# A change to a kernel

A Trainium2 kernel in Tile. Each change is traced through the code before it is run; then its result is given, and at the end why.

## The inputs

From the reference program:

~~~python
D_MODEL = 1024
BATCH = 1
SEQ = 1024
DEPTH = 2
GROUP_WIDTH = D_MODEL // 2
D_MIX = 3 * GROUP_WIDTH
BLOCK = 128
RMS_EPS = 1e-6
NEG_INF = -1e30
MLA_HEADS = 8
MLA_NOPE_DIM = 64
MLA_ROPE_DIM = 32
MLA_QK_DIM = MLA_NOPE_DIM + MLA_ROPE_DIM
MLA_V_DIM = 64
MLA_Q_LORA = 256
MLA_KV_LORA = 128
ROPE_THETA = 10000.0
CONV_DIM = GROUP_WIDTH
CONV_WIDTH = 3
SWA_HEADS = 8
SWA_KV_HEADS = 2
SWA_GROUP = SWA_HEADS // SWA_KV_HEADS
SWA_HEAD_DIM = 64
SWA_WINDOW = 128
IN_SPLITS = (
    MLA_Q_LORA, MLA_KV_LORA, MLA_ROPE_DIM, GROUP_WIDTH,
    CONV_DIM, CONV_DIM, CONV_DIM, GROUP_WIDTH,
    SWA_HEADS * SWA_HEAD_DIM, SWA_KV_HEADS * SWA_HEAD_DIM,
    SWA_KV_HEADS * SWA_HEAD_DIM, GROUP_WIDTH,
)
IN_COLS = sum(IN_SPLITS)
kernel_name = "hymba_mla_shortconv_swa_hybrid"
_drawn_inputs = setup_inputs
def setup_inputs(seed: int = 0) -> dict:
    key = jax.random.key(seed)
    ks = jax.random.split(key, 14)
    f32 = jnp.float32
    def nrm(k, shape, scale):
        return jax.random.normal(k, shape, f32) * scale
    def gain(k, n):
        return 1.0 + 0.02 * jax.random.normal(k, (DEPTH, n), f32)
    return {
        "x": jax.random.normal(ks[0], (BATCH, SEQ, D_MODEL), f32),
        "norm_g": gain(ks[1], D_MODEL),
        "w_in": nrm(ks[2], (DEPTH, D_MODEL, IN_COLS), D_MODEL ** -0.5),
        "mla_q_a_norm": gain(ks[3], MLA_Q_LORA),
        "mla_w_qb": nrm(ks[4], (DEPTH, MLA_Q_LORA, MLA_HEADS * MLA_QK_DIM), MLA_Q_LORA ** -0.5),
        "mla_kv_a_norm": gain(ks[5], MLA_KV_LORA),
        "mla_w_kvb": nrm(ks[6], (DEPTH, MLA_KV_LORA, MLA_HEADS * (MLA_NOPE_DIM + MLA_V_DIM)), MLA_KV_LORA ** -0.5),
        "mla_q_norm": gain(ks[7], MLA_QK_DIM),
        "mla_k_norm": gain(ks[8], MLA_QK_DIM),
        "conv_w": nrm(ks[9], (DEPTH, CONV_WIDTH, CONV_DIM), CONV_WIDTH ** -0.5),
        "swa_q_norm": gain(ks[10], SWA_HEAD_DIM),
        "swa_k_norm": gain(ks[11], SWA_HEAD_DIM),
        "swa_sinks": nrm(ks[12], (DEPTH, SWA_HEADS), 0.5),
        "w_out": nrm(ks[13], (DEPTH, D_MIX, D_MODEL), D_MIX ** -0.5),
    }
def setup_inputs(seed=0):
    import zlib
    import numpy as np
    out = dict(_drawn_inputs(seed))
    spreads = {}
    factors = {'norm_g': 2.693,
     'mla_q_a_norm': 8.0,
     'mla_kv_a_norm': 8.0,
     'mla_q_norm': 8.0,
     'mla_k_norm': 8.0,
     'swa_q_norm': 8.0,
     'swa_k_norm': 8.0,
     'swa_sinks': 200.0}
    for name, (base, spread) in spreads.items():
        noise = np.random.default_rng([zlib.crc32(name.encode()), seed]).standard_normal(out[name].shape)
        drawn = base * np.exp(spread * noise) if base else spread * noise
        out[name] = __import__('jax').numpy.asarray(drawn.astype(out[name].dtype))
    for name, factor in factors.items():
        out[name] = (out[name] * factor).astype(out[name].dtype)
    return out
~~~

## The kernel

This version passes the check below. Parts that the changes do not touch are left out, as marked.

~~~python
from contextlib import ExitStack
import numpy as np
import concourse.bass as bass
import concourse.tile as tile
from concourse import mybir
from concourse._compat import with_exitstack
from concourse.masks import make_identity
F32 = mybir.dt.float32
FR = mybir.dt.float32r
BF16 = mybir.dt.bfloat16
AF = mybir.ActivationFunctionType
ALU = mybir.AluOpType
AX = mybir.AxisListType
PSUM = bass.MemoryType.PSUM
DRAM = bass.MemoryType.DRAM
P = 128
S = 1024
D = 1024
NT = S // P
EPS = 1e-6
NEG = -1e30
QL, KL, RD = 256, 128, 32
GW = 512
H = 8
ND, VD, QK = 64, 64, 96
HALF = RD // 2
O_QL = 0
O_KL = QL
O_KR = QL + KL
O_GM = O_KR + RD
O_CH = O_GM + GW
O_CB = O_CH + GW
O_CC = O_CB + GW
O_GC = O_CC + GW
O_SQ = O_GC + GW
O_SK = O_SQ + GW
O_SV = O_SK + 128
O_GS = O_SV + 128
WMAX = 320
NG = 91
def f32(ap):
    return ap.bitcast(F32)
@with_exitstack
def trunk(ctx, tc, x, norm_g, w_in, w_qb, w_kvb, w_out, c_gain, c_rope, c_idb, c_ali, out):
# ... lines 45 to 47 left out
    def phase_pool(name, bufs=1):
        cm = tc.tile_pool(name=name, bufs=bufs, reuse_waits="tile")
        return cm, cm.__enter__()
    def close(cm):
        cm.__exit__(None, None, None)
    const = ctx.enter_context(tc.tile_pool(name="const", bufs=1))
    small = ctx.enter_context(tc.tile_pool(name="small", bufs=4))
    wp = ctx.enter_context(tc.tile_pool(name="wp", bufs=2))
    big = ctx.enter_context(tc.tile_pool(name="big", bufs=8))
    dram = ctx.enter_context(tc.tile_pool(name="dram", bufs=1, space=DRAM))
    ps = ctx.enter_context(tc.tile_pool(name="ps", bufs=2, space=PSUM))
    def a16(name, dt):
        return big.tile([P, 4096], dt, name=name, tag="A16")
    def ps_s():
        return ps.tile([P, 1024], F32, name="ps_s", tag="S")
    def ps_t():
        return ps.tile([P, 512], F32, name="ps_t", tag="T")
    def ps_g():
        return ps.tile([P, 512], F32, name="ps_g", tag="G")
    idn = const.tile([P, P], F32, name="idn")
    make_identity(nc, idn)
    half = const.tile([P, 8], F32, name="half")
    v.memset(half, -0.5)
    gains = const.tile([P, depth, NG], F32, name="gains")
    def load_gains():
        nc.sync.dma_start(out=gains, in_=c_gain)
        v.tensor_scalar(out=sqg, in0=sqg, scalar1=0.125, scalar2=None, op0=ALU.mult)
# ... lines 75 to 83 left out
    krg = gains[:, :, 59:91].rearrange("p l (a h) -> p l a h", a=2)
    x1p = dram.tile([S, D], F32, name="x1p")
    xmid = dram.tile([S, D], F32, name="xmid")
    def load_w(parts, K):
        W = sum(p.shape[2] for p in parts)
        hi = wp.tile([P, 8 * WMAX], FR, name="whi", tag="hi")[:, :K * W].rearrange("p (k w) -> p k w", k=K)
        lo = wp.tile([P, 8 * WMAX], FR, name="wlo", tag="lo")[:, :K * W].rearrange("p (k w) -> p k w", k=K)
        st = K // 4
        for k in range(0, K, st):
            raw = wp.tile([P, 2 * WMAX], F32, name="wraw", tag="raw", bufs=3)
            raw = raw[:, :st * W].rearrange("p (k w) -> p k w", k=st)
            off = 0
            for p in parts:
                w = p.shape[2]
                nc.sync.dma_start(out=raw[:, :, off:off + w], in_=p[:, k:k + st, :])
                off += w
            v.tensor_copy(hi[:, k:k + st], raw)
            g.tensor_tensor(out=lo[:, k:k + st], in0=raw, in1=f32(hi[:, k:k + st]), op=ALU.subtract)
        return hi, lo
    def mm3(o, pairs):
        n = len(pairs)
        for i, (lh, ll, rh, rl) in enumerate(pairs):
            pe.matmul(o, lhsT=lh, rhs=rh, start=(i == 0), stop=False)
            pe.matmul(o, lhsT=lh, rhs=rl, start=False, stop=False)
            pe.matmul(o, lhsT=ll, rhs=rh, start=False, stop=(i == n - 1))
    def rsqrt(name, ss, w, scale, eps):
        g.tensor_scalar(out=ss, in0=ss, scalar1=scale, scalar2=eps, op0=ALU.mult, op1=ALU.add)
        r = small.tile([P, w], F32, name=name)
        g.tensor_tensor(out=r, in0=ss, in1=half[:, 0:w], op=ALU.pow)
        return r
    def load_gain(l, sp):
        gb = sp.tile([P, D], F32, name="gb", tag="gb")
        nc.sync.dma_start(out=gb, in_=norm_g[l:l + 1, :].broadcast_to([P, D]))
        return gb
    def norm_rows(x1, gb, h):
        ss = small.tile([P, 1], F32, name="nss")
        s.activation(out=h, in_=x1, func=AF.Square, accum_out=ss)
        r = rsqrt("nr", ss, 1, 1.0 / D, EPS)
        v.scalar_tensor_tensor(out=h, in0=x1, scalar=r, in1=gb, op0=ALU.mult, op1=ALU.mult)
    def trans_rows(h, t, xT):
        tp = ps_s()
        for k in range(8):
            pe.transpose(tp[:, k * P:(k + 1) * P], h[:, k * P:(k + 1) * P], idn)
        tv = tp.rearrange("p (k q) -> p k q", k=8)
        hf, c = t // 4, (t % 4) * P
        if hf not in xT:
            xT[hf] = tuple(a16(n, FR).rearrange("p (k q) -> p k q", k=8) for n in ("xh", "xl"))
        xh, xl = xT[hf]
        s.copy(out=xh[:, :, c:c + P], in_=tv)
        v.tensor_tensor(out=xl[:, :, c:c + P], in0=tv, in1=f32(xh[:, :, c:c + P]), op=ALU.subtract)
    xT = {}
    hx = a16("hx", F32).rearrange("p (b d) -> p b d", b=4)
    c0, sp0 = phase_pool("ld0")
    x0 = {}
    def load_x0(t):
        x0[t] = sp0.tile([P, D], F32, name="x0", tag="x0", bufs=3)
        nc.sync.dma_start(out=x0[t], in_=x[0, t * P:(t + 1) * P, :])
    load_x0(0)
    gb = load_gain(0, sp0)
    load_x0(1)
    for t in range(NT):
        if t + 2 < NT:
            load_x0(t + 2)
        norm_rows(x0[t], gb, hx[:, t % 4])
        if t:
            trans_rows(hx[:, (t - 1) % 4], t - 1, xT)
    pending = [lambda: trans_rows(hx[:, (NT - 1) % 4], NT - 1, xT), lambda: close(c0)]
    for l in range(depth):
        win = w_in[l].rearrange("(k p) c -> p k c", p=P)
        wout = w_out[l].rearrange("(k p) c -> p k c", p=P)
        xin = x[0] if l == 0 else xmid
        xout = out[0] if l == depth - 1 else xmid
        def xblk(t):
            (xh, xl), c = xT[t // 4], (t % 4) * P
            return [(xh[:, k, c:c + P], xl[:, k, c:c + P]) for k in range(8)]
        def group_mm(t, w, W):
            o = ps_g()[:, :W]
            mm3(o, [(a, b, w[0][:, k], w[1][:, k]) for k, (a, b) in enumerate(xblk(t))])
            return o
        def chan_mm(w, c, hf):
            o = ps_g()
            mm3(o, [(w[0][:, k, c:c + P], w[1][:, k, c:c + P], xT[hf][0][:, k], xT[hf][1][:, k]) for k in range(8)])
            return o
        latf = a16("lat", F32)
        lat = latf[:, :NT * 384].rearrange("p (t c) -> p t c", t=NT)
        kr = latf[:, NT * 384:NT * 416].rearrange("p (t c) -> p t c", t=NT)
        sy = a16("sy", FR)
        vst = sy[:, 0:2048].rearrange("p (t a b d) -> p t a b d", t=NT, a=2, b=2)
        pts = sy[:, 2048:4096].rearrange("p (b a q) -> p b a q", b=2, a=2)
        p1 = p1_cm = None
        def latent(o, n, dst):
            sq = small.tile([P, WMAX], F32, name="psq", tag="psq", bufs=1)
            ss = small.tile([P, 1], F32, name="lss")
            s.activation(out=sq[:, :n], in_=o[:, :n], func=AF.Square, accum_out=ss)
            r = rsqrt("lr", ss, 1, 1.0 / n, EPS)
            v.tensor_scalar(out=dst, in0=o[:, :n], scalar1=r, scalar2=None, op0=ALU.mult)
        def unit_b(t, w):
            o = group_mm(t, w, 256)
            latent(o, KL, lat[:, t, QL:])
            ov = o[:, KL:256].rearrange("p (a d) -> p a d", a=2)
            s.copy(out=vst[:, t, :, 0, :], in_=ov)
            v.tensor_tensor(out=vst[:, t, :, 1, :], in0=ov, in1=f32(vst[:, t, :, 0, :]), op=ALU.subtract)
        def unit_a(t, w):
            o = group_mm(t, w, QL + RD)
            latent(o, QL, lat[:, t, :QL])
            s.copy(out=kr[:, t, :], in_=o[:, QL:])
        def load_c(kv):
            return load_w([win[:, :, O_SQ + kv * 256:O_SQ + kv * 256 + 256],
                           win[:, :, O_SK + kv * 64:O_SK + kv * 64 + 64]], 8)
        wb = load_w([win[:, :, O_KL:O_KL + KL], win[:, :, O_SV:O_SV + 128]], 8)
        if l == 0:
            load_gains()
        for t in range(NT):
            unit_b(t, wb)
            if t == 2:
                wc = load_c(0)
            if t >= 2 and pending:
                pending.pop(0)()
        while pending:
            pending.pop(0)()
        p1_cm, p1 = phase_pool(f"p1{l}")
        ali = p1.tile([P, H, 2 * P], BF16, name="ali")
        nc.sync.dma_start(out=ali, in_=c_ali)
        sx = a16("sx", FR)
        kst = sx[:, 0:2 * 9 * P].rearrange("p (a q) -> p a q", a=2)
        qst = sx[:, 2304:2304 + 1024].rearrange("p (b q) -> p b q", b=2)
# ... lines 210 to 212 left out
        def swa_a(kv, t, w):
            o = group_mm(t, w, WMAX)
            sq = small.tile([P, WMAX], F32, name="psq", tag="psq", bufs=1)
            s.activation(out=sq, in_=o, func=AF.Square)
            ss = small.tile([P, 5], F32, name="sss")
            v.tensor_reduce(out=ss, in_=sq.rearrange("p (h d) -> p h d", h=5), axis=AX.X, op=ALU.add)
            r = rsqrt("sr", ss, 5, 1.0 / 64, EPS)
            qn = p1.tile([P, 5, 2, 64], F32, name="qn", tag="qn", bufs=2)
            v.tensor_tensor(
                out=qn,
                in0=o.rearrange("p (h o d) -> p h o d", h=5, o=1).broadcast_to([P, 5, 2, 64]),
                in1=r.rearrange("p (h o u) -> p h o u", o=1, u=1).broadcast_to([P, 5, 2, 64]),
                op=ALU.mult)
            wq[kv, t] = qn.rearrange("p h o d -> p (h o d)")
        def swa_b(kv, t):
# ... lines 228 to 243 left out
            m = small.tile([P, 4], F32, name="sm")
            nm = small.tile([P, 4], F32, name="snm")
            ls = small.tile([P, 4], F32, name="sls")
            es = small.tile([P, 4], F32, name="ses")
            ri = small.tile([P, 4], F32, name="sri")
            pr = p1.tile([P, 4, 256], F32, name="pr", tag="pr", bufs=2)
# ... lines 250 to 271 left out
        def swa_d(kv, t):
            pr = wprob.pop((kv, t))
            blks = (0, 1) if t else (1,)
            for blk in blks:
                tp = ps_t()
                for h in range(4):
                    pe.transpose(tp[:, h * P:(h + 1) * P], pr[:, h, blk * P:(blk + 1) * P], idn)
                s.copy(out=pts[:, blk, 0], in_=tp)
                v.tensor_tensor(out=pts[:, blk, 1], in0=tp, in1=f32(pts[:, blk, 0]), op=ALU.subtract)
            av = ps_g()
            for blk in blks:
                vs = vst[:, t - 1 + blk, kv].rearrange("p b d -> p (b d)")
                for a in range(2):
                    pe.matmul(av, lhsT=vs, rhs=pts[:, blk, a], start=(blk == blks[0] and a == 0),
                              stop=(blk == 1 and a == 1))
            tmp = p1.tile([P, 2, P], F32, name="otmp", tag="otmp", bufs=2)
            a4 = av.rearrange("p (k e q) -> p k e q", k=2, e=2)
            s.copy(out=tmp[0:64], in_=a4[64:128, :, 0, :])
            s.copy(out=tmp[64:128], in_=a4[0:64, :, 1, :])
            for e in range(2):
                rr = slice(e * 64, e * 64 + 64)
                v.tensor_tensor(out=osw[rr, 2 * kv:2 * kv + 2, t * P:(t + 1) * P],
                                in0=a4[rr, :, e, :], in1=tmp[rr], op=ALU.add)
        uu = {}
        def unit_u(j, w, c, hf):
            o = chan_mm(w, c, hf)
            if c == 0:
                ch = p1.tile([P, 512], F32, name="ch", tag="gt", bufs=2)
                s.copy(out=ch, in_=o)
                uu[j, hf] = ch
                return
            if j not in uu:
                uu[j] = p1.tile([P, S + 2], F32, name="u", tag="u")
                g.memset(uu[j][:, 0:2], 0.0)
            v.tensor_tensor(out=uu[j][:, 2 + hf * 512:2 + hf * 512 + 512], in0=o, in1=uu.pop((j, hf)), op=ALU.mult)
        def load_u(j):
            return load_w([win[:, :, O_CH + j * P:O_CH + (j + 1) * P], win[:, :, O_CC + j * P:O_CC + (j + 1) * P]], 8)
        wa = load_w([win[:, :, O_QL:O_QL + QL], win[:, :, O_KR:O_KR + RD]], 8)
        steps = [(kv, t) for kv in range(2) for t in range(NT)]
        for i in range(len(steps) + 2):
            if 1 <= i <= len(steps):
                swa_b(*steps[i - 1])
            if i < len(steps):
                swa_a(*steps[i], wc)
            if i < NT:
                unit_a(i, wa)
            if i == NT - 1:
                wc = load_c(1)
                wu = load_u(0)
            if i >= len(steps) - 3 and i < len(steps) + 1:
                c = i - (len(steps) - 3)
                unit_u(0, wu, c % 2 * P, c // 2)
            if i >= 2:
                swa_d(*steps[i - 2])
        ycv = a16("ycv", F32).rearrange("p (k q) -> p k q", k=4)
        def silu_to(dst, o, mul):
            if not mul:
                s.activation(out=dst, in_=o, func=AF.Silu)
                return
            gt = p1.tile([P, 512], F32, name="gt", tag="gt", bufs=2)
            s.activation(out=gt, in_=o, func=AF.Silu)
            g.tensor_tensor(out=dst, in0=dst, in1=gt, op=ALU.mult)
# ... lines 334 to 363 left out
        at_cm, at = phase_pool(f"at{l}")
        y12 = []
        def split_y(hf):
            yh = a16("yh", FR).rearrange("p (k q) -> p k q", k=8)
            yl = a16("yl", FR).rearrange("p (k q) -> p k q", k=8)
            for k in range(8):
                src = (ycv if k < 4 else osw)[:, k % 4, hf * 512:hf * 512 + 512]
                s.copy(out=yh[:, k], in_=src)
                (g if k % 4 == 3 else v).tensor_tensor(out=yl[:, k], in0=src, in1=f32(yh[:, k]), op=ALU.subtract)
            y12.append((yh, yl))
        def unit_o(qd, t, w):
            rs, cs = slice(t * P, (t + 1) * P), slice(qd * 256, qd * 256 + 256)
            xr = at.tile([P, 256], F32, name="xr", tag="atmp", bufs=3)
            nc.sync.dma_start(out=xr, in_=xin[rs, cs])
            o = ps_g()[:, :256]
            (yh, yl), c = y12[t // 4], (t % 4) * P
            mm3(o, [(yh[:, k, c:c + P], yl[:, k, c:c + P], w[0][:, k], w[1][:, k]) for k in range(8)])
            v.tensor_tensor(out=xr, in0=o, in1=xr, op=ALU.add)
            nc.sync.dma_start(out=x1p[rs, cs], in_=xr)
        def load_o(qd):
            return load_w([wout[:, 4:12, qd * 256:qd * 256 + 256]], 8)
        wo = load_o(0)
        split_y(0)
# ... lines 387 to 390 left out
        pd = [t[:, 3072:4096].rearrange("p (a q) -> p a q", a=2) for t in (lhf, llf)]
        def lat_t(k, hf):
            gn = kag[:, l:l + 1] if k == 2 else qag[:, l, k:k + 1]
            tp = ps_t()
# ... lines 395 to 400 left out
        krr = at.tile([P, NT, 2, HALF], F32, name="krr", tag="krr")
        krs = at.tile([P, NT], F32, name="krs", tag="krs")
        idb = at.tile([P, 2 * P], BF16, name="idb", tag="idb")
        nc.sync.dma_start(out=idb, in_=c_idb)
        def rope_k():
            t1 = at.tile([P, S], F32, name="rt", tag="pt", bufs=3)
            t2 = at.tile([P, S], F32, name="rab", tag="pt", bufs=3)
# ... lines 408 to 416 left out
            v.tensor_scalar(out=krs, in0=krs, scalar1=QK * EPS, scalar2=None, op0=ALU.add)
        def rope_tab(tab, cs, gain):
            for i in range(2):
                for hh in range(2):
                    g.tensor_tensor(out=tab[:, :, i, hh, :], in0=cs[:, :, i],
                                    in1=gain[:, l:l + 1, hh, :].broadcast_to([P, NT, HALF]), op=ALU.mult)
        def rotate(out4, in4, cos4, sin4, a, b):
            g.tensor_tensor(out=a, in0=in4, in1=cos4, op=ALU.mult)
            g.tensor_tensor(out=b, in0=in4, in1=sin4, op=ALU.mult)
            g.tensor_tensor(out=out4[:, :, 0], in0=a[:, :, 0], in1=b[:, :, 1], op=ALU.subtract)
            g.tensor_tensor(out=out4[:, :, 1], in0=a[:, :, 1], in1=b[:, :, 0], op=ALU.add)
        def at_alloc():
            A = {}
            f = a16("qst", F32)
            A["q"] = f[:, :3072].rearrange("p (t h d) -> p t h d", t=NT, h=4)
            A["qt"] = f[:, 3072:3584].rearrange("p (t i a h) -> p t i a h", t=NT, i=2, a=2)
            A["cs"] = f[:, 3584:3840].rearrange("p (t i h) -> p t i h", t=NT, i=2)
            A["sc"] = f[:, 3968:4032].rearrange("p (g t h) -> p g t h", g=2, t=NT)
            nc.sync.dma_start(out=A["cs"], in_=c_rope.rearrange("(t p) a h -> p t a h", p=P))
            rope_tab(A["qt"], A["cs"], qrg)
            A["vs"] = a16("vs", FR).rearrange("p (r t h b d) -> p r t h b d", r=2, t=NT, h=2, b=2)
            return A
        kts, kns, qhl, ctr = {}, {}, {}, [0]
        def load_qkv():
            qkh = wp.tile([P, 8 * WMAX], FR, name="whi", tag="hi")
            qkl = wp.tile([P, 8 * WMAX], FR, name="wlo", tag="lo")
            wq = w_qb[l].rearrange("(k p) c -> p k c", p=P)
            for a, n, src in ((1536, 512, w_kvb[l][:, 0:512]), (2048, 512, w_kvb[l][:, 512:1024]),
                              (0, 384, wq[:, 0, 0:384]), (768, 384, wq[:, 1, 0:384]),
                              (384, 384, wq[:, 0, 384:768]), (1152, 384, wq[:, 1, 384:768])):
                raw = wp.tile([P, 2 * WMAX], F32, name="wraw", tag="raw", bufs=3)[:, :n]
# ... lines 448 to 451 left out
        def k1(hp, t):
            if hp not in kts:
                kts[hp] = a16("kt", FR).rearrange("p (b h q) -> p b h q", b=2, h=2)
            ts = slice(t * P, (t + 1) * P)
            c0 = 1536 + hp * 256
            o = ps_g()[:, :256]
            mm3(o, [(lh[:, 2, ts], ll[:, 2, ts], wqk[0][:, c0:c0 + 256], wqk[1][:, c0:c0 + 256])])
            o4 = o.rearrange("p (h d) -> p h d", h=2)
            sq = at.tile([P, 4, QK], F32, name="asq", tag="asq").rearrange("p h d -> p (h d)")[:, :128]
            sq = sq.rearrange("p (h d) -> p h d", h=2)
            s.activation(out=sq, in_=o4[:, :, 0:ND], func=AF.Square)
            ss = small.tile([P, 2], F32, name="ass")
            v.tensor_reduce(out=ss, in_=sq, axis=AX.X, op=ALU.add)
            v.tensor_scalar(out=ss, in0=ss, scalar1=krs[:, t:t + 1], scalar2=1.0 / QK, op0=ALU.add, op1=ALU.mult)
            r = small.tile([P, 2], F32, name="ar")
            g.tensor_tensor(out=r, in0=ss, in1=half[:, 0:2], op=ALU.pow)
            kn = at.tile([P, 2, QK], F32, name="kn", tag="kn", bufs=2)
            rb = r.rearrange("p (h o) -> p h o", o=1)
            v.tensor_tensor(out=kn[:, :, 0:ND], in0=o4[:, :, 0:ND], in1=rb.broadcast_to([P, 2, ND]), op=ALU.mult)
            g.tensor_tensor(out=kn[:, :, ND:], in0=krr[:, t:t + 1].rearrange("p t a h -> p t (a h)").broadcast_to([P, 2, RD]),
                            in1=rb.broadcast_to([P, 2, RD]), op=ALU.mult)
            vh = A["vs"][:, hp % 2, t, :, 0, :]
            s.copy(out=vh, in_=o4[:, :, ND:])
            v.tensor_tensor(out=A["vs"][:, hp % 2, t, :, 1, :], in0=o4[:, :, ND:], in1=f32(vh), op=ALU.subtract)
            kns[t] = kn
        def k2(hp, t):
            kn, kt, ts = kns.pop(t), kts[hp], slice(t * P, (t + 1) * P)
            tp = ps_t()[0:QK, :256]
            for h in range(2):
                pe.transpose(tp[:, h * P:(h + 1) * P], kn[:, h, :], idn)
            t2 = tp.rearrange("p (h q) -> p h q", h=2)
            s.mul(kt[0:QK, 0, :, ts], t2, kng[:, l:l + 1])
            v.scalar_tensor_tensor(out=kt[0:QK, 1, :, ts], in0=t2, scalar=kng[:, l:l + 1], in1=f32(kt[0:QK, 0, :, ts]),
                                   op0=ALU.mult, op1=ALU.subtract)
        def q1(gr, i):
            ts = slice(i * P, (i + 1) * P)
            o = ps_g()[:, :384]
            wc = [slice(k * 768 + gr * 384, k * 768 + gr * 384 + 384) for k in range(2)]
            mm3(o, [(lh[:, k, ts], ll[:, k, ts], wqk[0][:, wc[k]], wqk[1][:, wc[k]]) for k in range(2)])
            o4 = o.rearrange("p (h d) -> p h d", h=4)
            sq = at.tile([P, 4, QK], F32, name="asq", tag="asq")
            s.activation(out=sq, in_=o4, func=AF.Square)
            qs = A["q"][:, i]
            s.copy(out=qs, in_=o4)
            ss = small.tile([P, 4], F32, name="qss")
            v.tensor_reduce(out=ss, in_=sq, axis=AX.X, op=ALU.add)
            r = rsqrt("qr", ss, 4, 1.0 / QK, EPS)
            g.tensor_scalar(out=A["sc"][:, gr, i, :], in0=r, scalar1=float(QK) ** -0.5, scalar2=1.0, op0=ALU.mult, op1=ALU.mult)
            q4 = qs[:, :, ND:].rearrange("p n (a h) -> p n a h", a=2)
            ab = at.tile([P, 2, 4, 2, HALF], F32, name="rq", tag="rq")
            qt = A["qt"][:, i]
            rotate(q4, q4, qt[:, 0:1].broadcast_to([P, 4, 2, HALF]), qt[:, 1:2].broadcast_to([P, 4, 2, HALF]),
                   ab[:, 0], ab[:, 1])
        def q2(hp, i):
            tp = ps_t()[0:QK, :256]
            for h in range(2):
                pe.transpose(tp[:, h * P:(h + 1) * P], A["q"][:, i, (hp % 2) * 2 + h, :], idn)
            qh = at.tile([QK, 256], FR, name="qh", tag="qh", bufs=3)
            ql = at.tile([QK, 256], FR, name="ql", tag="ql", bufs=3)
            s.mul(qh, tp, qng[:, l:l + 1])
            v.scalar_tensor_tensor(out=ql, in0=tp, scalar=qng[:, l:l + 1], in1=f32(qh), op0=ALU.mult, op1=ALU.subtract)
            qhl[hp, i] = (qh, ql)
        def unit_s(hp, j, h):
            kt, prs = kts[hp], []
            for e in range(2):
                i = 2 * j + e
                n = (i + 1) * P
                hs = slice(h * P, (h + 1) * P)
                qh, ql = qhl[hp, i]
                sco = A["sc"][:, hp // 2, i, (hp % 2) * 2 + h:(hp % 2) * 2 + h + 1]
                sp = ps_s()
                for c0 in range(0, n, 512):
                    w = max(256, min(512, n - c0))
                    kk = slice(c0, c0 + w)
                    for ai, (a, b) in enumerate(((qh, 0), (qh, 1), (ql, 0))):
                        pe.matmul(sp[:, kk], lhsT=a[:, hs], rhs=kt[0:QK, b, h, kk], start=(ai == 0),
                                  stop=(ai == 2 and c0 + w < n))
                pe.matmul(sp[:, n - P:n], lhsT=idb[:, 0:P], rhs=idb[:, P:], start=False, stop=True)
                m = small.tile([P, 1], F32, name="am")
                v.tensor_reduce(out=m, in_=sp[:, :n], axis=AX.X, op=ALU.max)
                nm = small.tile([P, 1], F32, name="anm")
                v.tensor_scalar(out=nm, in0=m, scalar1=sco, scalar2=-1.0, op0=ALU.mult, op1=ALU.mult)
                pr = A["pr"][:, ctr[0] % 4]
                ctr[0] += 1
                ls = small.tile([P, 1], F32, name="als")
                s.activation(out=pr[:, :n], in_=sp[:, :n], func=AF.Exp, bias=nm, scale=sco, accum_out=ls)
                ri = small.tile([P, 1], F32, name="ari")
                v.reciprocal(out=ri, in_=ls)
# ... lines 540 to 542 left out
        def unit_t(hp, j, h, prs):
            av = ps_g()[:, :256]
            for bb in range(j + 1):
                last = bb == j
                tp = ps_t()
                pt = at.tile([P, 2, 512], FR, name="pt", tag="pt", bufs=3)
                if not last:
                    for q in range(2):
                        for e in range(2):
                            pe.transpose(tp[:, q * 256 + e * P:q * 256 + (e + 1) * P],
                                         prs[e][:, (2 * bb + q) * P:(2 * bb + q + 1) * P], idn)
                    lo_c, order = 0, ((2 * bb, 0), (2 * bb + 1, 1))
                else:
                    g.memset(f32(pt[:, :, 0:P]), 0.0)
                    pe.transpose(tp[:, P:2 * P], prs[1][:, (2 * j + 1) * P:(2 * j + 2) * P], idn)
                    for e in range(2):
                        pe.transpose(tp[:, 256 + e * P:256 + (e + 1) * P], prs[e][:, 2 * j * P:(2 * j + 1) * P], idn)
                    lo_c, order = P, ((2 * j + 1, 0), (2 * j, 1))
                s.copy(out=pt[:, 0, lo_c:], in_=tp[:, lo_c:])
                v.tensor_tensor(out=pt[:, 1, lo_c:], in0=tp[:, lo_c:], in1=f32(pt[:, 0, lo_c:]), op=ALU.subtract)
                for bi, (blk, q) in enumerate(order):
                    vb = A["vs"][:, hp % 2, blk, h].rearrange("p b d -> p (b d)")
                    for a in range(2):
                        pe.matmul(av, lhsT=vb, rhs=pt[:, a, q * 256:(q + 1) * 256],
                                  start=(bb == 0 and bi == 0 and a == 0), stop=(last and bi == 1 and a == 1))
            rr, ro = slice(h * 64, h * 64 + 64), slice(64 - h * 64, 128 - h * 64)
            tmp = at.tile([P, 256], F32, name="atmp", tag="atmp", bufs=3)
            s.copy(out=tmp[rr], in_=av[ro])
            v.tensor_tensor(out=tmp[rr], in0=av[rr], in1=tmp[rr], op=ALU.add)
            yv = gm[rr, hp, j * 256:(j + 1) * 256]
            g.tensor_tensor(out=yv, in0=yv, in1=tmp[rr], op=ALU.mult)
        p4 = {}
        def p4_setup():
            f = a16("p4", F32).rearrange("p (b d) -> p b d", b=4)
            p4["x"], p4["h"], p4["gb"] = f[:, 0:2], f[:, 2], f[:, 3]
            if l < depth - 1:
                nc.sync.dma_start(out=p4["gb"], in_=norm_g[l + 1:l + 2, :].broadcast_to([P, D]))
        def p4_mm(t):
            rs = slice(t * P, (t + 1) * P)
            x1 = p4["x"][:, t % 2]
            nc.sync.dma_start(out=x1, in_=x1p[rs, :])
            yb = at.tile([P, 2, 4, P], FR, name="yb", tag="pt", bufs=3)
            s.copy(out=yb[:, 0], in_=gm[:, :, rs])
            v.tensor_tensor(out=yb[:, 1], in0=gm[:, :, rs], in1=f32(yb[:, 0]), op=ALU.subtract)
            for hf in range(2):
                o = ps_g()
                mm3(o, [(yb[:, 0, k], yb[:, 1, k], wl[hf][0][:, k], wl[hf][1][:, k]) for k in range(4)])
                xs = x1[:, hf * 512:hf * 512 + 512]
                v.tensor_tensor(out=xs, in0=o, in1=xs, op=ALU.add)
            nc.sync.dma_start(out=xout[rs, :], in_=x1)
            if l < depth - 1:
                norm_rows(x1, p4["gb"], p4["h"])
        def p4_tr(t):
            if l < depth - 1:
                trans_rows(p4["h"], t, xTn)
        lts = [lambda k=k, hf=hf: lat_t(k, hf) for k, hf in ((2, 0), (2, 1), (0, 0), (1, 0), (0, 1), (1, 1))] + [rope_k]
        A = None
        start = []
        for i in range(NT):
            start += [lambda i=i: k1(0, i), lambda i=i: q1(0, i), lambda i=i: k2(0, i)]
        for qd in range(4):
            for t in range(NT):
                unit_o(qd, t, wo)
                if t == 1:
                    if qd < 3:
                        won = load_o(qd + 1)
                    else:
                        wqk = load_qkv()
                if lts:
                    lts.pop(0)()
                if qd == 3 and t >= 4:
                    if A is None:
                        A = at_alloc()
                    for _ in range(3):
                        start.pop(0)()
            wo = won
        A["pr"] = a16("apr", F32).rearrange("p (b d) -> p b d", b=4)
        while len(start) > 12:
            start.pop(0)()
        wl = [load_w([wout[:, 0:4, 0:512]], 4)]
        xTn = {}
        last = None
        q2(0, 0)
        q2(0, 1)
        p4t, done4 = [], set()
        def p4_step():
            if p4t:
                p4_tr(p4t.pop(0))
            if p4q:
                t = p4q.pop(0)
                p4_mm(t)
                p4t.append(t)
                done4.add(t)
        p4q = []
        for hp in range(4):
            ex, start = start, []
            if hp < 3:
                ex += [lambda t=0, n=hp + 1: k1(n, t)]
                for t in range(1, NT):
                    ex += [lambda t=t, n=hp + 1: k1(n, t), lambda t=t, n=hp + 1: k2(n, t - 1)]
                ex += [lambda n=hp + 1: k2(n, NT - 1)]
            tot, cum = len(ex), 0
            for j in range(4):
                for h in range(2):
                    u = unit_s(hp, j, h)
                    if hp == 1 and h == 1:
                        q1(1, 2 * j)
                        q1(1, 2 * j + 1)
                    cum += 4 * j + 3
                    if j == 0 and h == 0 and last is not None:
                        unit_t(*last)
                        last = None
                    while ex and (tot - len(ex)) < tot * cum / 72.0:
                        ex.pop(0)()
                    if last is not None:
                        unit_t(*last)
                    last = u
                    if h == 1 and (j < 3 or hp < 3):
                        nx = (hp, 2 * j + 2) if j < 3 else (hp + 1, 0)
                        q2(*nx)
                        q2(nx[0], nx[1] + 1)
                    if hp == 3:
                        if j == 0 and h == 0:
                            wl.append(load_w([wout[:, 0:4, 512:1024]], 4))
                            p4_setup()
                        if h == 0 and j:
                            p4q += [2 * j - 2, 2 * j - 1]
                        if j:
                            p4_step()
        unit_t(*last)
        p4q += [t for t in range(NT) if t not in p4q and t not in done4]
        while p4q:
            p4_step()
        xT = xTn
        pending = [lambda: trans_rows(p4["h"], NT - 1, xT)] if l < depth - 1 else []
        pending.append(lambda: close(at_cm))
    while pending:
        pending.pop(0)()
_INS = ["x", "norm_g", "w_in", "mla_w_qb", "mla_w_kvb", "w_out"]
_OUTS = [((1, S, D), "float32")]
def _gains(i):
    L = i["norm_g"].shape[0]
    rows = lambda a, n: np.asarray(a).reshape(L, -1, n).transpose(2, 0, 1)
    wide = lambda a: np.broadcast_to(np.asarray(a)[None], (P,) + np.asarray(a).shape)
    one = np.ones((QK - ND, L, 1), np.float32)
# ... lines 688 to 706 left out
def kernel(**inputs):
# ... lines 708 to 714 left out
    for name, a in [(n, inputs[n]) for n in _INS] + consts:
        a = np.ascontiguousarray(a)
        arrays[f"in_{name}_dram"] = a
        args.append(nc.dram_tensor(f"in_{name}_dram", a.shape, _mybir.dt.from_np(a.dtype), kind="ExternalInput").ap())
    for i, (shape, dtype) in enumerate(_OUTS):
        dt = _mybir.dt.from_np(np.dtype(dtype))
        args.append(nc.dram_tensor(f"out_{i}_dram", shape, dt, kind="ExternalOutput").ap())
# ... lines 722 to 726 left out
~~~

## The check

Each version is built for the chip and then run in the instruction-level simulator with its race detector on. The run must end, and the outputs must be finite and agree with the reference within bounds. A version can fail by a data race, a semaphore race, a deadlock, NaN or inf, wrong values, a read of memory that it has not written, or a refusal by the build. The simulator fills memory that was never written with NaN and refuses most reads of bytes that still belong to an earlier tile. Tile gives a tile its slot at its first write; tiles of one tag take their slots in the order in which the code first writes them, while other ready work may be reordered; a deadlock over slots is found when the kernel is built.

## Change 1, to the kernel above

~~~diff
--- before.py
+++ after.py
@@ -55,15 +55,22 @@
     wp = ctx.enter_context(tc.tile_pool(name="wp", bufs=2))
     big = ctx.enter_context(tc.tile_pool(name="big", bufs=8))
     dram = ctx.enter_context(tc.tile_pool(name="dram", bufs=1, space=DRAM))
-    ps = ctx.enter_context(tc.tile_pool(name="ps", bufs=2, space=PSUM))
+    pp = {}
+    def psum_plan(n_s, n_t, n_g):
+        if pp:
+            close(pp["cm"])
+        pp["cm"] = tc.tile_pool(name=f"ps{n_s}", bufs=2, space=PSUM, reuse_waits="tile")
+        pp["pool"] = pp["cm"].__enter__()
+        pp["n"] = n_s, n_t, n_g
+    psum_plan(1, 3, 3)
     def a16(name, dt):
         return big.tile([P, 4096], dt, name=name, tag="A16")
     def ps_s():
-        return ps.tile([P, 1024], F32, name="ps_s", tag="S")
+        return pp["pool"].tile([P, 1024], F32, name="ps_s", tag="S", bufs=pp["n"][0])
     def ps_t():
-        return ps.tile([P, 512], F32, name="ps_t", tag="T")
+        return pp["pool"].tile([P, 512], F32, name="ps_t", tag="T", bufs=pp["n"][1])
     def ps_g():
-        return ps.tile([P, 512], F32, name="ps_g", tag="G")
+        return pp["pool"].tile([P, 512], F32, name="ps_g", tag="G", bufs=pp["n"][2])
     idn = const.tile([P, P], F32, name="idn")
     make_identity(nc, idn)
     half = const.tile([P, 8], F32, name="half")
@@ -84,12 +91,12 @@
     krg = gains[:, :, 59:91].rearrange("p l (a h) -> p l a h", a=2)
     x1p = dram.tile([S, D], F32, name="x1p")
     xmid = dram.tile([S, D], F32, name="xmid")
-    def load_w(parts, K):
+    def load_w(parts, K, later=None, eng=None):
         W = sum(p.shape[2] for p in parts)
         hi = wp.tile([P, 8 * WMAX], FR, name="whi", tag="hi")[:, :K * W].rearrange("p (k w) -> p k w", k=K)
         lo = wp.tile([P, 8 * WMAX], FR, name="wlo", tag="lo")[:, :K * W].rearrange("p (k w) -> p k w", k=K)
         st = K // 4
-        for k in range(0, K, st):
+        def piece(k):
             raw = wp.tile([P, 2 * WMAX], F32, name="wraw", tag="raw", bufs=3)
             raw = raw[:, :st * W].rearrange("p (k w) -> p k w", k=st)
             off = 0
@@ -98,7 +105,13 @@
                 nc.sync.dma_start(out=raw[:, :, off:off + w], in_=p[:, k:k + st, :])
                 off += w
             v.tensor_copy(hi[:, k:k + st], raw)
-            g.tensor_tensor(out=lo[:, k:k + st], in0=raw, in1=f32(hi[:, k:k + st]), op=ALU.subtract)
+            (eng or g).tensor_tensor(out=lo[:, k:k + st], in0=raw, in1=f32(hi[:, k:k + st]), op=ALU.subtract)
+        ps_ = [lambda k=k: piece(k) for k in range(0, K, st)]
+        if later is None:
+            for f in ps_:
+                f()
+        else:
+            later += ps_
         return hi, lo
     def mm3(o, pairs):
         n = len(pairs)
@@ -111,10 +124,6 @@
         r = small.tile([P, w], F32, name=name)
         g.tensor_tensor(out=r, in0=ss, in1=half[:, 0:w], op=ALU.pow)
         return r
-    def load_gain(l, sp):
-        gb = sp.tile([P, D], F32, name="gb", tag="gb")
-        nc.sync.dma_start(out=gb, in_=norm_g[l:l + 1, :].broadcast_to([P, D]))
-        return gb
     def norm_rows(x1, gb, h):
         ss = small.tile([P, 1], F32, name="nss")
         s.activation(out=h, in_=x1, func=AF.Square, accum_out=ss)
@@ -133,21 +142,20 @@
         v.tensor_tensor(out=xl[:, :, c:c + P], in0=tv, in1=f32(xh[:, :, c:c + P]), op=ALU.subtract)
     xT = {}
     hx = a16("hx", F32).rearrange("p (b d) -> p b d", b=4)
-    c0, sp0 = phase_pool("ld0")
-    x0 = {}
+    x0 = a16("x0", F32).rearrange("p (b d) -> p b d", b=4)
     def load_x0(t):
-        x0[t] = sp0.tile([P, D], F32, name="x0", tag="x0", bufs=3)
-        nc.sync.dma_start(out=x0[t], in_=x[0, t * P:(t + 1) * P, :])
+        nc.sync.dma_start(out=x0[:, t % 4], in_=x[0, t * P:(t + 1) * P, :])
     load_x0(0)
-    gb = load_gain(0, sp0)
+    nc.sync.dma_start(out=hx[:, 3], in_=norm_g[0:1, :].broadcast_to([P, D]))
     load_x0(1)
+    load_x0(2)
     for t in range(NT):
-        if t + 2 < NT:
-            load_x0(t + 2)
-        norm_rows(x0[t], gb, hx[:, t % 4])
+        if t + 3 < NT:
+            load_x0(t + 3)
+        norm_rows(x0[:, t % 4], hx[:, 3], hx[:, t % 3])
         if t:
-            trans_rows(hx[:, (t - 1) % 4], t - 1, xT)
-    pending = [lambda: trans_rows(hx[:, (NT - 1) % 4], NT - 1, xT), lambda: close(c0)]
+            trans_rows(hx[:, (t - 1) % 3], t - 1, xT)
+    pending = [lambda: trans_rows(hx[:, (NT - 1) % 3], NT - 1, xT)]
     for l in range(depth):
         win = w_in[l].rearrange("(k p) c -> p k c", p=P)
         wout = w_out[l].rearrange("(k p) c -> p k c", p=P)
@@ -170,7 +178,6 @@
         sy = a16("sy", FR)
         vst = sy[:, 0:2048].rearrange("p (t a b d) -> p t a b d", t=NT, a=2, b=2)
         pts = sy[:, 2048:4096].rearrange("p (b a q) -> p b a q", b=2, a=2)
-        p1 = p1_cm = None
         def latent(o, n, dst):
             sq = small.tile([P, WMAX], F32, name="psq", tag="psq", bufs=1)
             ss = small.tile([P, 1], F32, name="lss")
@@ -190,17 +197,6 @@
         def load_c(kv):
             return load_w([win[:, :, O_SQ + kv * 256:O_SQ + kv * 256 + 256],
                            win[:, :, O_SK + kv * 64:O_SK + kv * 64 + 64]], 8)
-        wb = load_w([win[:, :, O_KL:O_KL + KL], win[:, :, O_SV:O_SV + 128]], 8)
-        if l == 0:
-            load_gains()
-        for t in range(NT):
-            unit_b(t, wb)
-            if t == 2:
-                wc = load_c(0)
-            if t >= 2 and pending:
-                pending.pop(0)()
-        while pending:
-            pending.pop(0)()
         p1_cm, p1 = phase_pool(f"p1{l}")
         ali = p1.tile([P, H, 2 * P], BF16, name="ali")
         nc.sync.dma_start(out=ali, in_=c_ali)
@@ -306,23 +302,39 @@
             v.tensor_tensor(out=uu[j][:, 2 + hf * 512:2 + hf * 512 + 512], in0=o, in1=uu.pop((j, hf)), op=ALU.mult)
         def load_u(j):
             return load_w([win[:, :, O_CH + j * P:O_CH + (j + 1) * P], win[:, :, O_CC + j * P:O_CC + (j + 1) * P]], 8)
-        wa = load_w([win[:, :, O_QL:O_QL + QL], win[:, :, O_KR:O_KR + RD]], 8)
-        steps = [(kv, t) for kv in range(2) for t in range(NT)]
+        wb = load_w([win[:, :, O_KL:O_KL + KL], win[:, :, O_SV:O_SV + 128]], 8)
+        if l == 0:
+            load_gains()
+        wc = load_c(0)
+        wa = wu = None
+        fill = [lambda t=t: unit_b(t, wb) for t in range(NT)]
+        steps = [(0, t) for t in range(NT)] + [None] + [(1, t) for t in range(NT)]
+        for _ in range(2):
+            fill.pop(0)()
         for i in range(len(steps) + 2):
-            if 1 <= i <= len(steps):
-                swa_b(*steps[i - 1])
-            if i < len(steps):
-                swa_a(*steps[i], wc)
-            if i < NT:
-                unit_a(i, wa)
-            if i == NT - 1:
+            cur, prv, old = (steps[k] if 0 <= k < len(steps) else None for k in (i, i - 1, i - 2))
+            if prv:
+                swa_b(*prv)
+            if cur:
+                swa_a(*cur, wc)
+            if i == 6:
+                wa = load_w([win[:, :, O_QL:O_QL + QL], win[:, :, O_KR:O_KR + RD]], 8)
+                fill = [lambda t=t: unit_a(t, wa) for t in range(NT)]
+            if i == 7:
                 wc = load_c(1)
+            if i == 14:
                 wu = load_u(0)
-            if i >= len(steps) - 3 and i < len(steps) + 1:
-                c = i - (len(steps) - 3)
-                unit_u(0, wu, c % 2 * P, c // 2)
-            if i >= 2:
-                swa_d(*steps[i - 2])
+                fill = [lambda c=c, hf=hf: unit_u(0, wu, c, hf) for hf in range(2) for c in (0, P)]
+            if fill:
+                fill.pop(0)()
+            if i == 8:
+                fill.pop(0)()
+            if old:
+                swa_d(*old)
+            if pending and i:
+                pending.pop(0)()
+        while fill:
+            fill.pop(0)()
         ycv = a16("ycv", F32).rearrange("p (k q) -> p k q", k=4)
         def silu_to(dst, o, mul):
             if not mul:
@@ -371,15 +383,21 @@
                 s.copy(out=yh[:, k], in_=src)
                 (g if k % 4 == 3 else v).tensor_tensor(out=yl[:, k], in0=src, in1=f32(yh[:, k]), op=ALU.subtract)
             y12.append((yh, yl))
+        xq = {}
+        def load_x(qd, hf):
+            xq[qd, hf] = at.tile([P, 4, 256], F32, name="xr", tag="pt", bufs=3)
+            cs = slice(qd * 256, qd * 256 + 256)
+            nc.sync.dma_start(out=xq[qd, hf], in_=xin[hf * 512:hf * 512 + 512, cs].rearrange("(t p) c -> p t c", p=P))
         def unit_o(qd, t, w):
-            rs, cs = slice(t * P, (t + 1) * P), slice(qd * 256, qd * 256 + 256)
-            xr = at.tile([P, 256], F32, name="xr", tag="atmp", bufs=3)
-            nc.sync.dma_start(out=xr, in_=xin[rs, cs])
             o = ps_g()[:, :256]
-            (yh, yl), c = y12[t // 4], (t % 4) * P
+            hf, c = t // 4, (t % 4) * P
+            yh, yl = y12[hf]
             mm3(o, [(yh[:, k, c:c + P], yl[:, k, c:c + P], w[0][:, k], w[1][:, k]) for k in range(8)])
-            v.tensor_tensor(out=xr, in0=o, in1=xr, op=ALU.add)
-            nc.sync.dma_start(out=x1p[rs, cs], in_=xr)
+            xr = xq[qd, hf]
+            v.tensor_tensor(out=xr[:, t % 4], in0=o, in1=xr[:, t % 4], op=ALU.add)
+            if t % 4 == 3:
+                cs = slice(qd * 256, qd * 256 + 256)
+                nc.sync.dma_start(out=x1p[hf * 512:hf * 512 + 512, cs].rearrange("(t p) c -> p t c", p=P), in_=xr)
         def load_o(qd):
             return load_w([wout[:, 4:12, qd * 256:qd * 256 + 256]], 8)
         wo = load_o(0)
@@ -420,18 +438,18 @@
                 for hh in range(2):
                     g.tensor_tensor(out=tab[:, :, i, hh, :], in0=cs[:, :, i],
                                     in1=gain[:, l:l + 1, hh, :].broadcast_to([P, NT, HALF]), op=ALU.mult)
-        def rotate(out4, in4, cos4, sin4, a, b):
-            g.tensor_tensor(out=a, in0=in4, in1=cos4, op=ALU.mult)
-            g.tensor_tensor(out=b, in0=in4, in1=sin4, op=ALU.mult)
-            g.tensor_tensor(out=out4[:, :, 0], in0=a[:, :, 0], in1=b[:, :, 1], op=ALU.subtract)
-            g.tensor_tensor(out=out4[:, :, 1], in0=a[:, :, 1], in1=b[:, :, 0], op=ALU.add)
+        def rotate(out4, in4, cos4, sin4, a, b, e1=g, e2=g):
+            e1.tensor_tensor(out=a, in0=in4, in1=cos4, op=ALU.mult)
+            e1.tensor_tensor(out=b, in0=in4, in1=sin4, op=ALU.mult)
+            e2.tensor_tensor(out=out4[:, :, 0], in0=a[:, :, 0], in1=b[:, :, 1], op=ALU.subtract)
+            e2.tensor_tensor(out=out4[:, :, 1], in0=a[:, :, 1], in1=b[:, :, 0], op=ALU.add)
         def at_alloc():
             A = {}
             f = a16("qst", F32)
             A["q"] = f[:, :3072].rearrange("p (t h d) -> p t h d", t=NT, h=4)
             A["qt"] = f[:, 3072:3584].rearrange("p (t i a h) -> p t i a h", t=NT, i=2, a=2)
             A["cs"] = f[:, 3584:3840].rearrange("p (t i h) -> p t i h", t=NT, i=2)
-            A["sc"] = f[:, 3968:4032].rearrange("p (g t h) -> p g t h", g=2, t=NT)
+            A["sc"] = f[:, 3968:4096].rearrange("p (s g t h) -> p s g t h", s=2, g=2, t=NT)
             nc.sync.dma_start(out=A["cs"], in_=c_rope.rearrange("(t p) a h -> p t a h", p=P))
             rope_tab(A["qt"], A["cs"], qrg)
             A["vs"] = a16("vs", FR).rearrange("p (r t h b d) -> p r t h b d", r=2, t=NT, h=2, b=2)
@@ -462,7 +480,7 @@
             s.activation(out=sq, in_=o4[:, :, 0:ND], func=AF.Square)
             ss = small.tile([P, 2], F32, name="ass")
             v.tensor_reduce(out=ss, in_=sq, axis=AX.X, op=ALU.add)
-            v.tensor_scalar(out=ss, in0=ss, scalar1=krs[:, t:t + 1], scalar2=1.0 / QK, op0=ALU.add, op1=ALU.mult)
+            g.tensor_scalar(out=ss, in0=ss, scalar1=krs[:, t:t + 1], scalar2=1.0 / QK, op0=ALU.add, op1=ALU.mult)
             r = small.tile([P, 2], F32, name="ar")
             g.tensor_tensor(out=r, in0=ss, in1=half[:, 0:2], op=ALU.pow)
             kn = at.tile([P, 2, QK], F32, name="kn", tag="kn", bufs=2)
@@ -496,12 +514,14 @@
             ss = small.tile([P, 4], F32, name="qss")
             v.tensor_reduce(out=ss, in_=sq, axis=AX.X, op=ALU.add)
             r = rsqrt("qr", ss, 4, 1.0 / QK, EPS)
-            g.tensor_scalar(out=A["sc"][:, gr, i, :], in0=r, scalar1=float(QK) ** -0.5, scalar2=1.0, op0=ALU.mult, op1=ALU.mult)
+            for k in range(2):
+                g.tensor_scalar(out=A["sc"][:, k, gr, i, :], in0=r, scalar1=(-1.0) ** k * float(QK) ** -0.5, scalar2=1.0,
+                                op0=ALU.mult, op1=ALU.mult)
             q4 = qs[:, :, ND:].rearrange("p n (a h) -> p n a h", a=2)
             ab = at.tile([P, 2, 4, 2, HALF], F32, name="rq", tag="rq")
             qt = A["qt"][:, i]
             rotate(q4, q4, qt[:, 0:1].broadcast_to([P, 4, 2, HALF]), qt[:, 1:2].broadcast_to([P, 4, 2, HALF]),
-                   ab[:, 0], ab[:, 1])
+                   ab[:, 0], ab[:, 1], v, v if gr == 0 else g)
         def q2(hp, i):
             tp = ps_t()[0:QK, :256]
             for h in range(2):
@@ -518,7 +538,7 @@
                 n = (i + 1) * P
                 hs = slice(h * P, (h + 1) * P)
                 qh, ql = qhl[hp, i]
-                sco = A["sc"][:, hp // 2, i, (hp % 2) * 2 + h:(hp % 2) * 2 + h + 1]
+                sco, nsc = (A["sc"][:, k, hp // 2, i, (hp % 2) * 2 + h:(hp % 2) * 2 + h + 1] for k in range(2))
                 sp = ps_s()
                 for c0 in range(0, n, 512):
                     w = max(256, min(512, n - c0))
@@ -530,7 +550,7 @@
                 m = small.tile([P, 1], F32, name="am")
                 v.tensor_reduce(out=m, in_=sp[:, :n], axis=AX.X, op=ALU.max)
                 nm = small.tile([P, 1], F32, name="anm")
-                v.tensor_scalar(out=nm, in0=m, scalar1=sco, scalar2=-1.0, op0=ALU.mult, op1=ALU.mult)
+                s.mul(nm, m, nsc)
                 pr = A["pr"][:, ctr[0] % 4]
                 ctr[0] += 1
                 ls = small.tile([P, 1], F32, name="als")
@@ -566,7 +586,7 @@
                         pe.matmul(av, lhsT=vb, rhs=pt[:, a, q * 256:(q + 1) * 256],
                                   start=(bb == 0 and bi == 0 and a == 0), stop=(last and bi == 1 and a == 1))
             rr, ro = slice(h * 64, h * 64 + 64), slice(64 - h * 64, 128 - h * 64)
-            tmp = at.tile([P, 256], F32, name="atmp", tag="atmp", bufs=3)
+            tmp = at.tile([P, 256], F32, name="atmp", tag="atmp", bufs=2)
             s.copy(out=tmp[rr], in_=av[ro])
             v.tensor_tensor(out=tmp[rr], in0=av[rr], in1=tmp[rr], op=ALU.add)
             yv = gm[rr, hp, j * 256:(j + 1) * 256]
@@ -599,10 +619,14 @@
         A = None
         start = []
         for i in range(NT):
-            start += [lambda i=i: k1(0, i), lambda i=i: q1(0, i), lambda i=i: k2(0, i)]
+            start += [lambda i=i: k1(0, i), lambda i=i: q1(0, i)] + ([lambda i=i: k2(0, i - 1)] if i else [])
+        start.append(lambda: k2(0, NT - 1))
+        load_x(0, 0)
         for qd in range(4):
             for t in range(NT):
                 unit_o(qd, t, wo)
+                if t % 4 == 1 and (qd, t) < (3, 4):
+                    load_x(qd + (t + 3) // 8, (t // 4 + 1) % 2)
                 if t == 1:
                     if qd < 3:
                         won = load_o(qd + 1)
@@ -617,14 +641,13 @@
                         start.pop(0)()
             wo = won
         A["pr"] = a16("apr", F32).rearrange("p (b d) -> p b d", b=4)
-        while len(start) > 12:
-            start.pop(0)()
-        wl = [load_w([wout[:, 0:4, 0:512]], 4)]
-        xTn = {}
-        last = None
+        psum_plan(2, 2, 2)
         q2(0, 0)
         q2(0, 1)
-        p4t, done4 = [], set()
+        wlp = []
+        wl = [load_w([wout[:, 0:4, 0:512]], 4, wlp)]
+        xTn, last = {}, None
+        p4q, p4t, done4 = [], [], set()
         def p4_step():
             if p4t:
                 p4_tr(p4t.pop(0))
@@ -633,51 +656,63 @@
                 p4_mm(t)
                 p4t.append(t)
                 done4.add(t)
-        p4q = []
+        nk1 = (1, 0, 1, 1, 1, 1, 2, 1)
+        k2q = []
         for hp in range(4):
-            ex, start = start, []
-            if hp < 3:
-                ex += [lambda t=0, n=hp + 1: k1(n, t)]
-                for t in range(1, NT):
-                    ex += [lambda t=t, n=hp + 1: k1(n, t), lambda t=t, n=hp + 1: k2(n, t - 1)]
-                ex += [lambda n=hp + 1: k2(n, NT - 1)]
-            tot, cum = len(ex), 0
+            nx1 = 0
             for j in range(4):
                 for h in range(2):
                     u = unit_s(hp, j, h)
-                    if hp == 1 and h == 1:
-                        q1(1, 2 * j)
-                        q1(1, 2 * j + 1)
-                    cum += 4 * j + 3
-                    if j == 0 and h == 0 and last is not None:
+                    first = j == 0 and h == 0 and last is not None
+                    if first:
                         unit_t(*last)
-                        last = None
-                    while ex and (tot - len(ex)) < tot * cum / 72.0:
-                        ex.pop(0)()
-                    if last is not None:
-                        unit_t(*last)
-                    last = u
                     if h == 1 and (j < 3 or hp < 3):
                         nx = (hp, 2 * j + 2) if j < 3 else (hp + 1, 0)
                         q2(*nx)
                         q2(nx[0], nx[1] + 1)
+                    new = []
+                    if hp == 0:
+                        for _ in range(4):
+                            if start:
+                                start.pop(0)()
+                    if hp < 3:
+                        for _ in range(nk1[2 * j + h]):
+                            k1(hp + 1, nx1)
+                            new.append((hp + 1, nx1))
+                            nx1 += 1
+                    if hp == 1:
+                        q1(1, 2 * j + h)
+                    if last is not None and not first:
+                        unit_t(*last)
+                    last = u
+                    for a in k2q:
+                        k2(*a)
+                    k2q = new
                     if hp == 3:
                         if j == 0 and h == 0:
-                            wl.append(load_w([wout[:, 0:4, 512:1024]], 4))
+                            wl.append(load_w([wout[:, 0:4, 512:1024]], 4, wlp, v))
                             p4_setup()
                         if h == 0 and j:
                             p4q += [2 * j - 2, 2 * j - 1]
                         if j:
+                            while wlp:
+                                wlp.pop(0)()
                             p4_step()
+                    if wlp and hp >= 2:
+                        wlp.pop(0)()
+                        if hp == 3 and wlp:
+                            wlp.pop(0)()
         unit_t(*last)
         p4q += [t for t in range(NT) if t not in p4q and t not in done4]
         while p4q:
             p4_step()
         xT = xTn
+        psum_plan(1, 3, 3)
         pending = [lambda: trans_rows(p4["h"], NT - 1, xT)] if l < depth - 1 else []
-        pending.append(lambda: close(at_cm))
+        close(at_cm)
     while pending:
         pending.pop(0)()
+    close(pp["cm"])
 _INS = ["x", "norm_g", "w_in", "mla_w_qb", "mla_w_kvb", "w_out"]
 _OUTS = [((1, S, D), "float32")]
 def _gains(i):
~~~

### Trace

1. The hunks in order.
- PSUM: pool `ps` becomes `psum_plan(n_s, n_t, n_g)`, with tags S, T, G.
- `load_w`: gains `later` and `eng`, and its pieces become closures.
- `load_gain` goes. Pool `ld0` becomes A16 tile `x0`, and the gain sits in `hx[:, 3]`.
- Phase 1: `unit_b`, `unit_a` and `unit_u` become a `fill` list. `steps` gets a `None`.
- `unit_o`: `xr` becomes a [P, 4, 256] tile in tag `pt`.
- `rotate` takes engines. `A["sc"]` doubles. One `tensor_scalar` moves to `g`, and `nm` becomes `s.mul`. `atmp` gets 2 slots.
- `start` order changes: `k2` lags by one.
- Head-pair loop: explicit k1/k2/q1 order, `k2q`, `wlp`.
- End: `psum_plan(1, 3, 3)`, and `close(at_cm)` runs at once.

2. PSUM space. An S tile is 4096 B, two banks; T and G are one each. Plan (1,3,3) takes 2+3+3 = 8 and plan (2,2,2) takes 4+2+2 = 8. The Trainium skill's PSUM page gives 8 banks, so both fit exactly. The old pool is exited before the new one is entered, so the sum never doubles.

3. Can tiles of the old plan be stuck when the new one needs their banks? At `psum_plan(2, 2, 2)` the last popped `start` entries must be able to finish. The list is k1(0), q1(0), k1(1), q1(1), k2(0), k1(2), q1(2), k2(1), k1(3), q1(3), k2(2), k1(4): 12 pops for t = 4..7. k1(4) needs a `kn` slot (2 of them). kns[3] holds one, and kns[2] was freed by k2(2). No old PSUM tile waits on code after the switch. `reuse_waits="tile"` is the form the phase pools already carry. Names "ps1" and "ps2" repeat; nothing printed settles whether a repeated pool name matters.

4. Input stage. Load t+3 writes `x0[:, (t+3)%4]`, the block of t-1, whose `norm_rows` was traced before. At t=0, block 3; at t=4, load 7 goes to block 3, last read at t=3. `hx[:, t % 3]` never touches block 3, the gain. `trans_rows` of t-3 precedes the write at t. The leftover is 7%3 = 1, matching `pending`.

5. A16 slots, 8 in all, layer 0. x0, hx, four xT tiles, lat and sy make 8. With `sx` they are nine, the ninth written while `hx` is still needed by the pending transpose at the end of i=1. Does the ninth wait on `hx`? `x0` was last read by `norm_rows(7)`, and `load_x0(0)` is also its first write, before `hx`. Whether slots come free-first or in rotation, the ninth gets that of `x0`. `osw` is visibly written in `swa_d`, first at i=2, after the transpose. Its allocation and lines 210 to 212 are left out. Layer 1: p4, four xT, lat, sy, sx make 8, and p4 frees at i=1.

6. Who writes `xT` block 7 before its read? `unit_b`: two before the loop, then t=2 at i=0 up to t=7 at i=5. `swa_a(0,7)` is at i=7. The transpose is at i=1, so every reader follows. `swa_d(0,0)` at i=2 reads `vst` 0, and later t are always ahead.

7. Weight slots (hi/lo, 2). wb, wc; at i=6 wa takes wb, last read at i=5. At i=7 `load_c(1)` follows `swa_a(0,7)`. `unit_a` pops: i=6, 7, twice at 8, 9, 10, 11, 12, which is 8. At i=14 `load_u(0)` takes wa. Four `unit_u` at i=14..17, order (0,0), (P,0), (0,1), (P,1), so `uu[j, hf]` exists before each pop. i=8 has cur None; i=9 prv None; i=10 old None. All are guarded.

8. Tag `pt`, 3 slots, with `rope_k` at qd=0, t=6. Written in order: xq(0,0), (0,1), (1,0), t1, t2. t1 takes the slot of (0,0), stored at t=3. t2 needs (0,1), released only after `unit_o(0,7)`, traced later. A cycle? `unit_o(0,7)` needs G, y12, wo and its own xq, none of which depends on t2, so it can be scheduled first. Loads: t=1 gives (qd,1); t=5 gives (qd+1,0); the last is (3,1), and `(3, 5) < (3, 4)` is false. Each precedes its use. Sizes are 4096 B, as for the other `pt` tiles.

9. `kn`, 2 slots, in hp=0. First unit pops q1(4), k2(3), k1(5), q1(5), then k1(1,0). Live are kns[4] and kns[5]; the third waits for k2(0,4) in the next unit while its `o` holds one of two G slots. k2(0,4) needs only T and a kn. The T tiles before it are q2(0,2) and q2(0,3), and the qh slot of q2(0,3) waits on `unit_s(0,0,1)`; that needs S slots and pr blocks 2, 3. No G. It closes. k1(0,6) then waits on k2(0,5), again free of G; q1(6) uses the other G slot.

10. Middle trip, `nk1` = 2 at unit 6: kns[4] waits in `k2q` while k1(5) and k1(6) run. k1(6) holds one G slot; q1 (hp=1) and `unit_t` pass through the other; k2(4) then frees. Unit 7: k1(7) waits on k2(5), same shape. The counts sum to 8. Keys of `kns` do not collide: (1,0) against 5, 6, 7, and (1,1) is made after k2(0,7).

11. Is `kt` complete before `unit_s`? hp=0, j=0 reads 0:256, k2(0), k2(1) done. j=1 reads to 512; k2(3) popped in unit 0. j=2 reads 512:768; k2(4), k2(5) popped in unit 1. j=3 needs 6, 7, popped in unit 2. For later pairs block 7 comes in unit 0 of the next pair, and j=3 is the first reader.

12. Overwrites. q1(1,i) at hp=1 rewrites `A["q"][:, i]`; q2(1,i) was issued at the preceding h=1. q2(2,0), q2(2,1) follow q1(1,0), q1(1,1). `vs` ring: k1(hp+1,0) writes the half that the last unit of hp-1 reads; the `first` branch puts that `unit_t` ahead. `pr` ring of 4: two in use, two being written.

13. `sc`: 128 elements = 2·2·8·4 in 3968:4096, inside 4096, above cs ending at 3840. `nm` = m·(−scale), the same value; `s.mul` with a [P,1] operand appears in k2. The `g.tensor_scalar` with `krs` touches SBUF only. `rotate` on `v` is SBUF with tracked dependences. The Trainium skill does not say whether GpSimd takes a pointer scalar there.

14. `wlp`: K=4 gives 4 pieces, popped in units 0..3 of hp=2. The second load's 4 pieces go two by two in units 0, 1 of hp=3. `p4_mm` starts at j=1. wqk is last used at hp=2, so the hi slot is free. The second-half xT tiles at unit 7 of hp=3 can take qst and kt, done after `unit_s(3,3,1)`.

15. SBUF: `ld0` is gone, `atmp` loses 1 KiB, nothing grows. At the end, `trans_rows` reads p4 in `big`, so early `close(at_cm)` is harmless; `p4` is rebound only after i=1.

16. No fault found. The riskiest new access is the third `kn` of k1(1,0), and it closes because `k2` takes only `ps_t()`. The remaining doubt is pool reopening under repeated names and the unseen `swa_b` with one S slot. The forecast is a pass.

Verdict before the run: it passes the check (chance of passing: 80 in 100).

### Result

The version passed the check.

## Why change 1 passed

A near version was refused by the build:

~~~text
ValueError: Not enough space for pool "p10" with 27.03125 kb per partition, max_allocated=0 in MemoryType.SB. There was 11.46875 kb per partition left
  Pool allocated at kernel.py:50
  line 751, in kernel: trunk(tc, *args)
~~~

From that version to this one (the hunks that bear on the fault; 9 others are left out):

~~~diff
--- before.py
+++ after.py
@@ -118,8 +125,4 @@
         g.tensor_tensor(out=r, in0=ss, in1=half[:, 0:w], op=ALU.pow)
         return r
-    def load_gain(l, sp):
-        gb = sp.tile([P, D], F32, name="gb", tag="gb")
-        nc.sync.dma_start(out=gb, in_=norm_g[l:l + 1, :].broadcast_to([P, D]))
-        return gb
     def norm_rows(x1, gb, h):
         ss = small.tile([P, 1], F32, name="nss")
@@ -140,19 +143,18 @@
     xT = {}
     hx = a16("hx", F32).rearrange("p (b d) -> p b d", b=4)
-    c0, sp0 = phase_pool("ld0")
-    x0 = {}
+    x0 = a16("x0", F32).rearrange("p (b d) -> p b d", b=4)
     def load_x0(t):
-        x0[t] = sp0.tile([P, D], F32, name="x0", tag="x0", bufs=3)
-        nc.sync.dma_start(out=x0[t], in_=x[0, t * P:(t + 1) * P, :])
+        nc.sync.dma_start(out=x0[:, t % 4], in_=x[0, t * P:(t + 1) * P, :])
     load_x0(0)
-    gb = load_gain(0, sp0)
+    nc.sync.dma_start(out=hx[:, 3], in_=norm_g[0:1, :].broadcast_to([P, D]))
     load_x0(1)
+    load_x0(2)
     for t in range(NT):
-        if t + 2 < NT:
-            load_x0(t + 2)
-        norm_rows(x0[t], gb, hx[:, t % 4])
+        if t + 3 < NT:
+            load_x0(t + 3)
+        norm_rows(x0[:, t % 4], hx[:, 3], hx[:, t % 3])
         if t:
-            trans_rows(hx[:, (t - 1) % 4], t - 1, xT)
-    pending = [lambda: trans_rows(hx[:, (NT - 1) % 4], NT - 1, xT), lambda: close(c0)]
+            trans_rows(hx[:, (t - 1) % 3], t - 1, xT)
+    pending = [lambda: trans_rows(hx[:, (NT - 1) % 3], NT - 1, xT)]
     for l in range(depth):
         win = w_in[l].rearrange("(k p) c -> p k c", p=P)
@@ -703,8 +708,10 @@
             p4_step()
         xT = xTn
+        psum_plan(1, 3, 3)
         pending = [lambda: trans_rows(p4["h"], NT - 1, xT)] if l < depth - 1 else []
-        pending.append(lambda: close(at_cm))
+        close(at_cm)
     while pending:
         pending.pop(0)()
+    close(pp["cm"])
 _INS = ["x", "norm_g", "w_in", "mla_w_qb", "mla_w_kvb", "w_out"]
 _OUTS = [((1, S, D), "float32")]
~~~

The easiest place to break is SBUF space. The change opens `phase_pool(f"p1{l}")` before the first `unit_b`, while the base kernel drained `pending`, which held `close(c0)`, before opening it.

In the near version pool `ld0` was still open at that point. It held three `x0` tiles and `gb`, 4 KiB each per partition, 16 KiB in all. The build needed 27.03125 KiB for "p10" and had 11.46875 left. With `ld0` gone, 27.46875 KiB would be left, so the pool fits with 0.4375 KiB (448 bytes) to spare.

The lines that hold this are `x0 = a16("x0", F32)...` and the gain placed in `hx[:, 3]`. Both use A16 slots already reserved by `big`. Row blocks rotate with `t % 3`, so the gain is never overwritten.

The same overlap stood one layer on. The near version deferred `close(at_cm)` through `pending`, past the opening of "p11". Three `pt` slots alone are 12 KiB, and 12 + 27.03125 exceeds 27.46875, taking "p11" as the same size. That second refusal is likely (not run). The immediate `close(at_cm)` removes it.

The deciding rule, that pools open together must fit together, comes from the message. The lifetimes come from the code.

On a chip. No chip run of this version is shown, and a pass in the simulator leaves that open.

The trace in hindsight. The forecast was right, but the trace only half reached the real risk. Step 15 has the deciding fact, "`ld0` is gone", yet it never notes that `p1` now opens earlier. It calls the early `close(at_cm)` "harmless" where it is needed for space. Step 16 names the `kn` slots as the riskiest access instead.

One detail is false. Step 10 sets key (1,0) "against 5, 6, 7". It is live beside 4, 5 and 6, and is popped at the end of unit 1, before 7 is made. No collision follows.

The other counts recompute correctly: 8 banks, 12 pops, 8 `unit_a` calls, `nk1` sum 8, 128 `sc` elements.

The pass settles the doubts over repeated pool names and one S slot. Steps 5 and 8 leaned on left-out lines (`osw`, `rope_k`).

To carry over. When a change opens a pool earlier or defers a close through a queue such as `pending`, list which pools are open together at that point and compare their sum with the space, even if no pool has grown.
